# A change to a kernel

A Trainium2 kernel in Tile. Each change is traced through the code before it is run; then its result is given, and at the end why.

## The inputs

From the reference program:

~~~python
D_MODEL = 1024
BATCH = 1
SEQ = 256
DEPTH = 2
CHUNK = 64
Q_BLOCK = 128
A_HEADS = 8
A_HEAD_DIM = 64
A_WIDTH = A_HEADS * A_HEAD_DIM
IDX_HEADS = 8
IDX_DIM = 64
TOPK_MAX = 256
B_WIDTH = 512
B_GROUPS = 8
SHORT_CONV = 3
C_WIDTH = 512
POOL_WINDOWS = (2, 4, 8, 16)
C_GROUPS = len(POOL_WINDOWS)
C_GROUP_DIM = C_WIDTH // C_GROUPS
D_HEADS = 8
D_NOPE = 64
D_ROPE = 32
D_V = 64
Q_LORA = 384
KV_LORA = 256
ROPE_BASE = 10000.0
D_FF = 2816
FFN_CONV = 3
LN_EPS = 1e-5
RMS_EPS = 1e-6
DN_ALPHA = (2 * DEPTH) ** 0.25
DN_BETA = (8 * DEPTH) ** -0.25
NEG = -1e30
EVEN_SIZES = (A_WIDTH, A_WIDTH, A_WIDTH, IDX_HEADS * IDX_DIM, IDX_DIM, IDX_HEADS,
              B_WIDTH, B_WIDTH, B_WIDTH)
EVEN_IN = sum(EVEN_SIZES)
EVEN_OUT = A_WIDTH + B_WIDTH
ODD_SIZES = (C_WIDTH, Q_LORA, KV_LORA, D_ROPE)
ODD_IN = sum(ODD_SIZES)
ODD_OUT = C_WIDTH + D_HEADS * D_V
N_EVEN = (DEPTH + 1) // 2
N_ODD = DEPTH // 2
DEPTH_2 = 1
HEAD_DIM = 64
N_HEADS_SB = 8
N_HEADS_FOX = 8
N_HEADS_MOBA = 8
def setup_inputs(seed=0):
    out = dict(first_inputs(seed))
    for name, value in second_inputs(seed + 1).items():
        if name != "x":
            out[name + "_2"] = value
    return out
def setup_inputs(seed=0):
    import zlib
    import numpy as np
    out = dict(_drawn_inputs(seed))
    spreads = {}
    factors = {'ada_b': 3.943,
     'ln_mix_g': 3.239,
     'ln_mix_b': 2.726,
     'ln_ffn_g': 3.396,
     'ln_ffn_b': 3.044,
     'q_norm_g': 8.0,
     'w_uq': 3.067,
     'kv_norm_g': 8.0,
     'norm_mix_2': 4.403,
     'norm_mlp_2': 9.459,
     'norm_final_2': 7.376}
    for name, (base, spread) in spreads.items():
        noise = np.random.default_rng([zlib.crc32(name.encode()), seed]).standard_normal(out[name].shape)
        drawn = base * np.exp(spread * noise) if base else spread * noise
        out[name] = __import__('jax').numpy.asarray(drawn.astype(out[name].dtype))
    for name, factor in factors.items():
        out[name] = (out[name] * factor).astype(out[name].dtype)
    return out
~~~

## The kernel

This version passes the check below. Parts that the changes do not touch are left out, as marked.

~~~python
import math
from contextlib import ExitStack, nullcontext
import numpy as np
import concourse.bacc as _bacc
import concourse.bass as bass
import concourse.tile as tile
from concourse import mybir
from concourse._compat import with_exitstack
from concourse.bass_utils import run_bass_kernel_spmd
F32 = mybir.dt.float32
F32R = mybir.dt.float32r
AF = mybir.ActivationFunctionType
ALU = mybir.AluOpType
AX = mybir.AxisListType
P = 128
S = 256
D = 1024
KT = D // P
DFF = 2816
NFF = DFF // P
DFF2 = 4096
NFF2 = DFF2 // P
ALPHA = 4.0 ** 0.25
LN_EPS = 1e-5
RMS_EPS = 1e-6
NEG = -1e30
BIG = 1e33
SLOT = 2080
HALF = 1040
RAW_BUFS = 3
W_BUFS = 5
LAG = 3
AHEAD = 1
SLICES = [(0, 2), (2, 2), (4, 2), (6, 1), (7, 1)]
HOLD = 5
RES_AT = 4
SLAG = 1
FR = 0.8
EARLY = 1
START_HOLD = 1
PE_GATES = [(0, 2)]
XS = [((0, 0), (0, 0)), ((1, 1), (1, 0)), ((0, 0), (0, 0))]
SKIP = 1
HOLD_AT = 2
SK = [4, 4, 4, 4, 4]
PM_BUFS = 3
RATES = [2.5, 0.5, 1.0, 1.0, 0.5, 0.5]
VROWS = [("lmg", 16), ("lmb", 16), ("lfg", 16), ("lfb", 16), ("nm2", 8), ("nl2", 8),
         ("psc", 4), ("qng", 3), ("kvg", 2), ("ecw", 12)]
VOFF = {}
# ... lines 51 to 54 left out
NV = _o
def shape_constants():
# ... lines 57 to 60 left out
    def qk(fn):
        m = fn(q[:, None], q[None, :]).astype(np.float64)
        return np.concatenate([m[:P, :P], m[P:, :]], axis=1).astype(f)
# ... lines 64 to 72 left out
    pm = np.concatenate([past, full, past], axis=1)
    blk["pm01"] = pm.astype(f)
    blk["pmneg"] = np.where(pm, 0.0, NEG).astype(f)
    blk["ntail"] = -(k >= t).astype(f)
    blk["ntone"] = -np.ones((P, P), f)
    blk["tri"] = np.concatenate([(k <= t), full], axis=1).astype(f)
    sw = np.zeros((P, P), f)
# ... lines 80 to 103 left out
COFF, CARR = shape_constants()
NC = CARR.shape[1]
@with_exitstack
def tile_model(ctx: ExitStack, tc: tile.TileContext, I, consts_ap, out, stop=None):
    nc = tc.nc
    v, sc, te, gp = nc.vector, nc.scalar, nc.tensor, nc.gpsimd
    cpool = ctx.enter_context(tc.tile_pool(name="consts", bufs=1))
    state = ctx.enter_context(tc.tile_pool(name="state", bufs=1))
    ring = ctx.enter_context(tc.tile_pool(name="ring", bufs=W_BUFS))
    work = ctx.enter_context(tc.tile_pool(name="work", bufs=2))
    pacc = ctx.enter_context(tc.tile_pool(name="pacc", bufs=4, space=bass.MemoryType.PSUM))
    psc = ctx.enter_context(tc.tile_pool(name="psc", bufs=4, space=bass.MemoryType.PSUM))
    cnt = [0]
    def nm(s):
        cnt[0] += 1
        return f"{s}{cnt[0]}"
    ctile = cpool.tile([P, NC], F32, name="ctile")
    def C(n, a=0, b=None):
        o, w = COFF[n]
        return ctile[:, o + a:o + (w if b is None else b)]
    ident = C("ident")
    xr = state.tile([P, 2, D], F32, name="resid")
    vcol = cpool.tile([P, NV], F32, name="vcol")
    fcw = cpool.tile([P, 264], F32, name="fcw")
    cond = cpool.tile([P, KT], F32, name="cond")
    ones = cpool.tile([P, P], F32, name="ones")
    lneps = cpool.tile([P, 1], F32, name="lneps")
    rmseps = cpool.tile([P, 1], F32, name="rmseps")
    bfg = cpool.tile([8, 1], F32, name="bfg")
# ... lines 133 to 135 left out
    def flat(name, shape):
        a = I[name]
        nd = len(a.shape)
        s = " ".join(f"d{i}" for i in range(nd))
        return a.rearrange(f"{s} -> ({s})").rearrange("(r p) -> r p", p=P)
    hT = [state.tile([P, KT, S], F32R, name="hT_hi"), state.tile([P, KT, S], F32R, name="hT_lo")]
    def hpick(a, k):
        return hT[a][:, k, :]
# ... lines 144 to 146 left out
    def pump():
        rate[1] += rate[0]
        while rate[1] >= 1.0 and pending:
            rate[1] -= 1.0
            pending.pop(0)()
        if not pending:
            rate[1] = 0.0
    def drain_until(done):
        while pending and not done():
            pending.pop(0)()
    later = []
    held = {"n": 0, "skip": 0}
    def hold(n, skip=0, **ins):
        held.update(n=n, skip=skip, **ins)
    def behind(eng):
        ins = held.get(eng) if held["n"] and held["skip"] <= 0 else None
        return tc.issue_after(ins.ins) if ins is not None else nullcontext()
    def wload(src, kvsplit=False):
        a, b = src.shape[1], src.shape[2]
        raw = ring.tile([P, SLOT], F32, tag="raw", name=nm("raw"), bufs=RAW_BUFS)
# ... lines 167 to 169 left out
        for a0 in range(0, a, step):
            an = min(step, a - a0)
            r = raw[:, a0 * b:(a0 + an) * b]
            hi = ring.tile([P, HALF], F32R, tag="whi", name=nm("whi"))[:, :an * b]
            lo = ring.tile([P, HALF], F32R, tag="wlo", name=nm("wlo"))[:, :an * b]
# ... lines 175 to 196 left out
    def rows(ap2, k0, nk, c0, ncol):
        return ap2[k0 * P:(k0 + nk) * P, c0:c0 + ncol].rearrange("(k p) c -> p k c", p=P)
    def acc_tile():
        return pacc.tile([P, 512], F32, tag="acc", name=nm("acc"))
    def sc_tile():
        return psc.tile([P, 512], F32, tag="sc", name=nm("sc"))
    def mm3(out_ap, lhs, rhs, first, last):
        for n, (a, b) in enumerate(((0, 0), (0, 1), (1, 0))):
            te.matmul(out_ap, lhs(a), rhs(b), start=(first and n == 0),
                      stop=(last and n == 2), skip_group_check=True)
    def colproj(src2, c0, widths, xT, nk, evac, kc=4, pair=False):
        ncol = max(o + m for o, m in widths)
        banks = [acc_tile() for _ in range((len(widths) + 1) // 2)]
        for k0 in range(0, nk, kc):
            kn = min(kc, nk - k0)
            w = wload(rows(src2, k0, kn, c0, ncol))
            for j, (o, m) in enumerate(widths):
                ps = banks[j // 2][:m, (j % 2) * 256:(j % 2) * 256 + 256]
                for k in range(kn):
                    kk = k0 + k
                    mm3(ps, lambda i: w(i, k)[:, o:o + m], lambda i: xT[i][:, kk, :],
                        kk == 0 and j % 2 == 0, kk == nk - 1)
                if k0 + kn == nk and (j % 2 == 1 or j == len(widths) - 1):
                    if pair:
                        evac(j // 2, banks[j // 2])
                        continue
                    for i in range(j - j % 2, j + 1):
                        evac(i, banks[i // 2][:widths[i][1], (i % 2) * 256:(i % 2) * 256 + 256])
    def two(ps):
        return ps.rearrange("p (a b) -> p a b", a=2)
    def cols(n):
        return [(i * P, P) for i in range(n)]
    def rowproj(src2, c0, ncol, pick, order, evac, skew=0, spread=False):
        nh = ncol // 512
        kc = 2048 // ncol
        banks = [[sc_tile() if spread and t == 0 else acc_tile() for _ in range(nh)]
                 for t in range(2)]
        nk = len(order)
        ws = {}
        def mms(i, t, hs):
            kk = order[i]
            for n, (a, b) in enumerate(((0, 0), (0, 1), (1, 0))):
                for h in hs:
                    te.matmul(banks[t][h], pick(a, kk)[:, t * P:(t + 1) * P],
                              ws[i][0](b, ws[i][1])[:, h * 512:(h + 1) * 512],
                              start=(i == 0 and n == 0), stop=(i == nk - 1 and n == 2))
        tail = nk - skew
        for i in range(0, nk, kc):
            w = wload(rows(src2, order[i], kc, c0, ncol))
            for k in range(kc):
                ws[i + k] = (w, k)
            if i < tail:
                for t in range(2):
                    for k in range(kc):
                        mms(i + k, t, range(nh))
        if skew:
            for t in range(2):
                for h in range(nh):
                    for i in range(tail, nk):
                        mms(i, t, [h])
                    evac(t, h, banks[t][h])
        else:
            for t in range(2):
                for h in range(nh):
                    evac(t, h, banks[t][h])
    def split(hi, lo, src):
        return sc.copy(hi, src), v.tensor_tensor(lo, src, hi.bitcast(F32), ALU.subtract)
    last_hT = [None]
    RES = v
    ct = work.tile([P, P], F32, tag="vt", name="ct", bufs=1)
# ... lines 267 to 272 left out
    bcol = cpool.tile([P, 2, KT], F32, name="bcol")
    sc.copy(bcol[:, 0, :], ps[:, 8:16])
    sc.activation(bcol[:, 1, :], ps[:, 16:24], AF.Identity, bias=1.0)
    def V(n, i=0, w=1):
        return vcol[:, VOFF[n] + i:VOFF[n] + i + w]
    def load_vectors():
        vt = work.tile([P, P], F32, tag="vt", name="vt", bufs=1)
        for n, src in (("lmg", "ln_mix_g"), ("lmb", "ln_mix_b"), ("lfg", "ln_ffn_g"),
                       ("lfb", "ln_ffn_b"), ("nm2", "norm_mix_2"), ("nl2", "norm_mlp_2"),
                       ("psc", "pool_scale"), ("qng", "q_norm_g"), ("kvg", "kv_norm_g"),
                       ("ecw", "ev_conv_w")):
            f = flat(src, None)
            nc.sync.dma_start(vt[VOFF[n]:VOFF[n] + f.shape[0], :], f)
        ps = sc_tile()
        te.transpose(ps[:, :NV], vt[:NV, :], ident[:NV, :NV])
        v.tensor_copy(vcol, ps[:, :NV])
    with tc.tile_pool(name="blk1", bufs=1) as b1:
        accs = {}
        modcol = b1.tile([P, 2, 6, KT], F32, name="modcol")
        moddone = set()
        def mod_chunk(l, p, k, eng):
            def go():
                if k == 0:
                    acc = b1.tile([P, D], F32, tag="macc", name=nm("macc"), bufs=2)
                    gp.memset(acc, 0.0)
                    nc.sync.dma_start(acc[0:1, :], I["ada_b"][l:l + 1, p * D:(p + 1) * D])
                    accs[l, p] = acc
                acc = accs[l, p]
                w = b1.tile([P, D], F32, tag="ada", name=nm("ada"), bufs=3)
                nc.sync.dma_start(w, I["ada_w"][l, k * P:(k + 1) * P, p * D:(p + 1) * D])
                eng.scalar_tensor_tensor(acc, w, cond[:, k:k + 1], acc, ALU.mult, ALU.add)
                if k == KT - 1:
                    finish(l, p)
            return go
        gates = {}
        def finish(l, p):
            acc = accs.pop((l, p))
            if p in (2, 5):
                g = b1.tile([P, D], F32, tag="gate", name=nm("gate"))
# ... lines 312 to 325 left out
        def gate_chunk(l, p, h, k):
            def go():
                c0 = p * D + h * 512
                if k == 0:
                    accs[l, p, h] = pacc.tile([P, 512], F32, tag="acc", name=nm("gacc"))
                ps = accs[l, p, h]
                if k in (0, 4):
                    brow = accs[l, p] = b1.tile([1, 256], F32, tag="brow", name=nm("brow"))
                    nc.sync.dma_start(brow, I["ada_b"][l:l + 1, c0 + k * 64:c0 + k * 64 + 256])
                w = b1.tile([P, D], F32, tag="ada", name=nm("ada"), bufs=3)
# ... lines 336 to 344 left out
                if k == KT - 2:
                    if (l, p) not in gates:
                        gates[l, p] = b1.tile([P, D], F32, tag="gate", name=nm("gate"))
# ... lines 348 to 351 left out
        def queue_mod(l, p, eng):
            if (l, p) in PE_GATES:
                for h in range(2):
                    for k in range(0, KT, 2):
                        pending.append(gate_chunk(l, p, h, k))
                return
            for k in range(KT):
                pending.append(mod_chunk(l, p, k, eng))
        def need(l, p):
            drain_until(lambda: (l, p) in moddone)
        def to_hT(xh, A, B):
# ... lines 363 to 367 left out
            for fp in range(KT // 2):
                ps = banks[fp]
                hf = work.tile([P, 2, S], F32, tag="hf", name=nm("hf"))
# ... lines 371 to 385 left out
        def stats_half(st, s, h):
            v.bn_stats(st[:, h, :], s[:, h * 512:(h + 1) * 512])
        def norm_rows(s, st, eps, ms, into=None, apply=True, on_act=(0, 0), sq=None):
            mv = None if sq is not None else work.tile([P, 2], F32, tag="bmv", name=nm("bmv"))
            if sq is None:
                v.bn_aggr(mv, st)
            rs = work.tile([P, 1], F32, tag="brs", name=nm("brs"))
# ... lines 393 to 395 left out
            elif ms:
                m2 = work.tile([P, 1], F32, tag="bm2", name=nm("bm2"))
# ... lines 398 to 403 left out
            if ms:
                xh = into if into is not None else work.tile([P, D], F32, tag="xh", name=nm("xh"))
            if not apply:
                return xh, rs
            if any(on_act) and not ms:
                nb = work.tile([P, 1], F32, tag="bm2", name=nm("bnb"))
# ... lines 410 to 423 left out
        def new_stats():
            return work.tile([P, 2, 6], F32, tag="bst", name=nm("bst"))
        def mod_AB(l, psh, psc_, g, b):
            A = b1.tile([P, KT], F32, tag="mA", name=nm("mA"), bufs=2)
            B = b1.tile([P, KT], F32, tag="mB", name=nm("mB"), bufs=2)
            s1 = modcol[:, l, psc_, :]
            if g is None:
                v.tensor_scalar(A, s1, 1.0, None, ALU.add)
                return A, modcol[:, l, psh, :]
            v.scalar_tensor_tensor(A, s1, 1.0, g, ALU.add, ALU.mult)
            v.scalar_tensor_tensor(B, s1, 1.0, b, ALU.add, ALU.mult)
            v.tensor_tensor(B, B, modcol[:, l, psh, :], ALU.add)
            return A, B
        def bcast(name, l):
            t = b1.tile([P, D], F32, tag="lnrow", name=nm("lnrow"))
            with tc.issue_after(last_dma[0].ins):
                nc.sync.dma_start(t, I[name][l].partition_broadcast(P))
            return t
        class Block1Out:
            def __init__(self, G, gname, bname, l, alpha, last=None):
                self.G, self.alpha, self.last = G, alpha, last
                self.g, self.b, self.l = gname, bname, l
                self.s = [work.tile([P, D], F32, tag="xh", name=nm("xh")) for _ in range(2)]
                self.st = [new_stats() for _ in range(2)]
                self.xh = [None, None]
            def evac(self, t, h, ps):
# ... lines 450 to 453 left out
                if h == 1:
                    if self.last is None:
                        self.xh[t] = norm_rows(self.s[t], self.st[t], lneps, False, on_act=XS[0][t])
                    else:
                        g, b = self.last
                        mv, rs = self.rstd(t)
                        sq = work.tile([P, 2], F32, tag="bsq", name=nm("bsq"))
# ... lines 461 to 470 left out
            def rstd(self, t):
                mv = work.tile([P, 2], F32, tag="bmv", name=nm("bmv"))
                v.bn_aggr(mv, self.st[t])
                rs = work.tile([P, 1], F32, tag="brs", name=nm("brs"))
                sc.activation(rs, mv[:, 1:2], AF.Sqrt, bias=lneps)
                v.reciprocal(rs, rs)
                return mv, rs
            def residual(self):
                with tc.issue_after(last_hT[0].ins):
                    self.residual_now()
            def residual_now(self):
                g = bcast(self.g, self.l)
                for t in range(2):
                    RES.scalar_tensor_tensor(xr[:, t, :], self.xh[t], self.alpha, g, ALU.mult, ALU.mult)
                b = bcast(self.b, self.l)
                for t in range(2):
                    RES.scalar_tensor_tensor(xr[:, t, :], b, self.alpha, xr[:, t, :], ALU.mult, ALU.add)
        def softmax_rows(ap, L, act=False):
            nmx = ap.tile([P, 2], F32, tag="nmx", name=nm("nmx"), bufs=4)
            sums = ap.tile([P, 2], F32, tag="sums", name=nm("sums"), bufs=4)
            Pm = ap.tile([P, 384], F32, tag="Pm", name=nm("Pm"), bufs=PM_BUFS)
# ... lines 492 to 502 left out
        def probs_T(ap, Pm):
            pt = sc_tile()
            for b in range(3):
                te.transpose(pt[:, b * P:(b + 1) * P], Pm[:, b * P:(b + 1) * P], ident)
            PT = ap.tile([P, 384], F32, tag="PT", name=nm("PT"), bufs=2)
            sc.copy(PT, pt[:, :384])
            return PT
        def pv(o, h, vt_, PT):
            r = o[(h % 2) * 64:(h % 2) * 64 + 64, :]
            te.matmul(r[:, 0:S], vt_[:, 0, h * 64:(h + 1) * 64], PT[:, 0:S], start=True, stop=False,
                      skip_group_check=True)
            te.matmul(r[:, P:S], vt_[:, 1, h * 64:(h + 1) * 64], PT[:, S:384], start=False,
                      stop=True, skip_group_check=True)
        def scores(h, qT, kz):
            s = sc_tile()
            for t, c in ((0, slice(0, P)), (1, slice(P, 384))):
                te.matmul(s[:, c], qT[:, h // 2, t * P:(t + 1) * P], kz[:, h, 0:(t + 1) * P],
                          start=True, stop=True, skip_group_check=True)
            return s
        def attn_pairs(ap, logits, vt_, yT, f0, act=False):
            o = None
            Pm = {}
            for h in range(8 + LAG):
                if h < 8:
                    Pm[h] = softmax_rows(ap, logits(h), act)
                h -= LAG
                if h < 0:
                    continue
                if h % 2 == 0:
                    o = sc_tile()
                pv(o, h, vt_, probs_T(ap, Pm.pop(h)))
                if h % 2 == 1:
                    f = f0 + h // 2
                    sc.copy(yT[0][:, f, :], o[:, :S])
                    v.tensor_tensor(yT[1][:, f, :], o[:, :S], yT[0][:, f, :].bitcast(F32),
                                    ALU.subtract)
        def new_kz(ap, tag="kz", bufs=1):
            kz = ap.tile([P, 8, S], F32, tag=tag, name=nm(tag), bufs=bufs)
            k2 = kz.rearrange("p (a two) s -> p two a s", two=2)
            gp.memset(k2[64:128, 0], 0.0)
            gp.memset(k2[0:64, 1], 0.0)
            return kz
        def kz_evac(kz):
            k4 = kz.rearrange("p (a b two) s -> p a two b s", b=2, two=2)
            def ev(j, ps):
                sc.copy(k4[0:64, j, 0], two(ps)[0:64])
                sc.copy(k4[64:128, j, 1], two(ps)[64:128])
            return ev
        def q_evac(qT, scale):
            def ev(j, ps):
                sc.activation(qT[:, 2 * j:2 * j + 2, :], two(ps), AF.Copy, scale=scale)
            return ev
        def start(ap, w, qT, kz, qi, ev_ki):
            banks = [acc_tile() for _ in range(4)] + [sc_tile() for _ in range(3)]
            xT = ap.tile([P, KT, S], F32, tag="yT0", name="xT")
            accs0 = [b1.tile([P, D], F32, tag="macc", name=nm("macc"), bufs=2) for _ in range(2)]
            accs0 = [a.rearrange("p (two c) -> p two c", two=2) for a in accs0]
            def acc_of(f0, n):
                return accs0[f0 // 4][:, :, (f0 % 4) * P:(f0 % 4 + n) * P]
            spare = [0]
            def ada_tile():
                spare[0] += 1
                i = (spare[0] - 1) % 6
                if i < 3:
                    return b1.tile([P, D], F32, tag="ada", name=nm("ada"), bufs=3)
                if i == 3:
                    return ap.tile([P, 2, 512], F32, tag="vt_", name=nm("ada")).rearrange(
                        "p a b -> p (a b)")
                if i == 4:
                    return ap.tile([P, 4, S], F32, tag="ycv", name=nm("ada")).rearrange(
                        "p a b -> p (a b)")
                return ap.tile([P, KT, S], F32, tag="yT1", name=nm("ada")).rearrange(
# ... lines 575 to 590 left out
            def prep(f0, nf):
# ... lines 592 to 596 left out
                AB = b1.tile([P, 4], F32, tag="AB", name=nm("AB"), bufs=2)
                v.reduce_sum(AB[:, :2 * nf], ps[:, :2 * nf * P].rearrange("p (a b) -> p a b", b=P),
                             AX.X)
                AB = AB[:, :2 * nf].rearrange("p (a b) -> p a b", a=2)
                v.tensor_tensor(AB, AB, bcol[:, :, f0:f0 + nf], ALU.add)
                hf = work.tile([P, 2, S], F32, tag="hf", name=nm("hf"))
# ... lines 603 to 605 left out
                return split(hT[0][:, f0:f0 + nf, :], hT[1][:, f0:f0 + nf, :], hf[:, :nf, :])
            def load(f0, nf, ins):
                if START_HOLD:
                    hold(100, dve=ins[1], act=ins[0])
                ws = [wload(rows(w, f0, nf, 0, D)), wload(rows(w, f0, nf, 1536, 584))]
                hold(0)
                return ws
            def mms(f0, nf, ws):
                out = []
                for k in range(nf):
                    kk = f0 + k
                    for j in range(13):
                        wj, o = (ws[0], j * P) if j < 8 else (ws[1], (j - 8) * P)
                        m = P if j < 12 else 72
                        out.append((banks[j // 2][:m, (j % 2) * S:(j % 2) * S + S], wj, k, o, m, kk,
                                    kk == 0 and j % 2 == 0))
                return out
            def run(ms):
                for ps, wj, k, o, m, kk, first in ms:
                    mm3(ps, lambda i: wj(i, k)[:, o:o + m], lambda i: hT[i][:, kk, :], first,
                        kk == KT - 1)
# ... lines 627 to 657 left out
        def even_mixer(G):
            w = I["ev_w_in"][0]
            with tc.tile_pool(name="even", bufs=1) as ap:
                qi = ap.tile([P, 4, S], F32, tag="qi", name="qi")
                kiz = ap.tile([P, 2, S], F32, name="kiz")
                wiT = ap.tile([8, S], F32, name="wiT")
                ws = ap.tile([P, 2, 8], F32, name="ws")
                qT = ap.tile([P, 4, S], F32, name="qT")
# ... lines 666 to 668 left out
                def ev_ki(ps):
                    sc.copy(kiz[0:64, 0, :], ps[0:64, :])
                    sc.copy(kiz[64:128, 1, :], ps[0:64, :])
                    sc.copy(wiT, ps[64:72, :])
# ... lines 673 to 680 left out
                score = ap.tile([P, 384], F32, name="score")
                qs = ((0, slice(0, P)), (1, slice(P, 384)))
                for h in range(8):
# ... lines 684 to 688 left out
                    rel = ap.tile([P, 384], F32, tag="L", name=nm("rel"), bufs=2)
# ... lines 690 to 697 left out
                left = ap.tile([P, 384], F32, name="left")
                for t, c in qs:
                    for r in range(8):
                        src = score if r == 0 else left
                        m8 = ap.tile([P, 8], F32, tag="m8", name=nm("m8"), bufs=2)
                        v.max(m8, src[:, c])
                        v.match_replace(left[:, c], m8, src[:, c], -3e38)
                dm = ap.tile([P, 384], F32, name="dm")
                v.tensor_tensor(dm, left, score, ALU.is_equal)
                v.scalar_tensor_tensor(dm, dm, BIG, C("adist"), ALU.mult, ALU.add)
                yT = [ap.tile([P, 8, S], F32R, tag=f"yT{i}", name=nm("yT")) for i in range(2)]
                vt_ = ap.tile([P, 2, 512], F32, tag="vt_", name="vt_")
                rowproj(w, 1024, 512, hpick, range(KT), lambda t, h, ps: sc.copy(vt_[:, t, :], ps))
                def logits(h):
                    s = scores(h, qT, kz)
                    L = ap.tile([P, 384], F32, tag="L", name=nm("L"), bufs=2)
                    v.scalar_tensor_tensor(L, dm, -(2.0 ** -(h + 1)), s[:, :384], ALU.mult, ALU.add)
                    return L
                attn_pairs(ap, logits, vt_, yT, 0, True)
                cx = ap.tile([P, 4, S], F32, tag="qi", name="cx")
                y = ap.tile([P, 4, S], F32, tag="ycv", name="ycv")
                def ev_cx(j2, ps):
                    c = slice(2 * j2, 2 * j2 + 2)
                    v.tensor_tensor(cx[:, c, :], two(ps), cx[:, c, :], ALU.mult)
                    for j in (2 * j2, 2 * j2 + 1):
                        sc.activation(y[:, j, :], cx[:, j, :], AF.Copy, scale=V("ecw", 8 + j))
                        v.scalar_tensor_tensor(y[:, j, 1:], cx[:, j, :S - 1], V("ecw", 4 + j),
                                               y[:, j, 1:], ALU.mult, ALU.add)
                        v.scalar_tensor_tensor(y[:, j, 2:], cx[:, j, :S - 2], V("ecw", j),
                                               y[:, j, 2:], ALU.mult, ALU.add)
                def ev_b(j2, ps):
                    c = slice(2 * j2, 2 * j2 + 2)
                    f = slice(4 + 2 * j2, 6 + 2 * j2)
                    v.tensor_tensor(y[:, c, :], two(ps), y[:, c, :], ALU.mult)
                    split(yT[0][:, f, :], yT[1][:, f, :], y[:, c, :])
# ... lines 733 to 740 left out
        def odd_mixer(G):
            w = I["od_w_in"][0]
            with tc.tile_pool(name="odd", bufs=1) as ap:
                lat = ap.tile([P, 5, S], F32, tag="lat", name="lat")
                kh = ap.tile([96, 8, S], F32, name="kh")
                qh = ap.tile([96, 8, S], F32, name="qh")
                kr = ap.tile([96, S], F32, name="kr")
                ln_ = [ap.tile([P, 5, S], F32R, tag=f"latn{i}", name=nm("latn")) for i in range(2)]
                ssq = sc_tile()
                def ev_lat(j0):
                    def ev(j, ps):
                        kk = j0 + j
                        sc.copy(lat[:, kk, :], ps)
                        sq = ap.tile([P, S], F32, tag="ptmp", name=nm("latsq"), bufs=3)
                        sc.activation(sq, ps, AF.Square)
                        i = 0 if kk < 3 else 1
                        te.matmul(ssq[:, i * S:(i + 1) * S], ones, sq, start=(kk == 0),
                                  stop=(kk in (2, 4)), skip_group_check=True)
                    return ev
                colproj(w, 512, cols(3), hT, KT, ev_lat(0))
                def ev_kv(j, ps):
                    if j < 2:
                        ev_lat(3)(j, ps)
                    else:
                        sc.copy(kr[64:96, :], ps[64:96, :])
                colproj(w, 896, [(0, P), (P, P), (192, 96)], hT, KT, ev_kv)
                rb = ap.tile([P, 2, S], F32, name="rb")
# ... lines 768 to 777 left out
                def rope(dst, src):
                    ps = sc_tile()
                    te.matmul(ps[:96, :S], C("swap", 0, 96)[:96], src[0:96, :], start=True, stop=True)
                    t1 = ap.tile([P, S], F32, tag="ptmp", name=nm("rope1"), bufs=3)
                    v.tensor_tensor(t1[64:96], ps[64:96, :S], C("sin")[64:96], ALU.mult)
                    t2 = ap.tile([P, S], F32, tag="ptmp", name=nm("rope2"), bufs=3)
                    v.tensor_tensor(t2[64:96], src[64:96, :], C("cos")[64:96], ALU.mult)
                    v.tensor_tensor(dst, t1[64:96], t2[64:96], ALU.add)
# ... lines 786 to 788 left out
                yc = [ap.tile([P, 4, S], F32R, name=nm("yc")) for i in range(2)]
                pw = ap.tile([P, 4, P], F32, name="poolw")
                nc.sync.dma_start(pw, I["pool_w"][0].rearrange("g c d -> c g d"))
                def ev_u(j, ps):
                    u = ap.tile([P, S], F32, tag="u", name=nm("u"), bufs=2)
                    sc.copy(u, ps)
                    cur = u
                    for i in range(j + 1):
                        sh = 1 << i
                        nx = ap.tile([P, S], F32, tag="ptmp", name=nm("ptmp"), bufs=3)
# ... lines 799 to 812 left out
                def ev_q(j0):
                    def ev(j, ps):
                        sc.copy(qh[:, j0 + j, :], ps)
                        rope(qh[64:96, j0 + j, :], qh[:, j0 + j, :])
                    return ev
# ... lines 818 to 829 left out
                vt_ = ap.tile([P, 5, S], F32, tag="lat", name="vt_o").rearrange("p a b -> p (a b)")
# ... lines 831 to 838 left out
                def logits(h):
                    s = sc_tile()
                    for t, c in ((0, slice(0, P)), (1, slice(P, 384))):
                        te.matmul(s[:, c], qh[:, h, t * P:(t + 1) * P], kh[:, h, 0:(t + 1) * P],
                                  start=True, stop=True, skip_group_check=True)
                    L = ap.tile([P, 384], F32, tag="L", name=nm("L"), bufs=2)
                    v.scalar_tensor_tensor(L, s[:, :384], 96 ** -0.5, C("adm"), ALU.mult, ALU.add)
                    return L
                yd = [ap.tile([P, 5, S], F32R, tag=f"latn{i}", name=nm("yd")) for i in range(2)]
# ... lines 848 to 854 left out
        def ffn(l, G_of, alpha):
            wu = I["ffn_w_up"][l]
            with tc.tile_pool(name="ffn", bufs=1) as fp:
                hid = [fp.tile([P, NFF, S], F32R, name=nm("hid")) for _ in range(2)]
                last = None
                if l == 1:
                    last = [fp.tile([P, D], F32, name=nm("lastrow")) for _ in range(2)]
                    for t_, n_ in zip(last, ("ln_ffn_g", "ln_ffn_b")):
                        sc.dma_start(t_, I[n_][l].partition_broadcast(P))
                def conv(ps2, j0):
                    uu = fp.tile([P, 2, S], F32, tag="cu", name=nm("cu"), bufs=3)
                    for i in range(2):
                        j, u, ps = j0 + i, uu[:, i, :], ps2[:, i * S:(i + 1) * S]
                        wc = [fcw[:, (l * 3 + k) * 44 + j:(l * 3 + k) * 44 + j + 1] for k in range(3)]
                        sc.activation(u, ps, AF.Copy, scale=wc[2])
                        v.scalar_tensor_tensor(u[:, 1:], ps[:, :S - 1], wc[1], u[:, 1:], ALU.mult,
                                               ALU.add)
                        v.scalar_tensor_tensor(u[:, 2:], ps[:, :S - 2], wc[0], u[:, 2:], ALU.mult,
                                               ALU.add)
                    return uu
                for cp in range(NFF // 2):
                    vals = []
                    def ev_val(_, ps):
                        vals.append(conv(ps, 2 * cp))
                    def ev_gate(_, ps):
                        u = conv(ps, NFF + 2 * cp)
                        sc.activation(u, u, AF.Silu)
                        v.tensor_tensor(u, u, vals[0], ALU.mult)
                        c = slice(2 * cp, 2 * cp + 2)
                        split(hid[0][:, c, :], hid[1][:, c, :], u)
                    colproj(wu, cp * 256, cols(2), hT, KT, ev_val, kc=8, pair=True)
                    colproj(wu, DFF + cp * 256, cols(2), hT, KT, ev_gate, kc=8, pair=True)
                rate[0] = RATES[3 * l + 2]
                need(l, 5)
# ... lines 889 to 891 left out
        def setup_rest():
            nc.sync.dma_start(ctile[:, P:], consts_ap[:, P:])
            fv = work.tile([P, D], F32, tag="xh", name="fv")[:88, :384].rearrange(
# ... lines 895 to 898 left out
            for t in range(3):
                ps = sc_tile()
                te.transpose(ps[:, :88], fv[:, t, :], ident[:88, :88])
                v.tensor_copy(fcw[:, t * 88:(t + 1) * 88], ps[:, :88])
# ... lines 903 to 905 left out
        def dump():
            for t in range(2):
                nc.sync.dma_start(out[t * P:(t + 1) * P, :], xr[:, t, :])
        for l in range(2):
# ... lines 910 to 914 left out
            A, B = mod_AB(l, 3, 4, V("lmg", 8 * l, 8), V("lmb", 8 * l, 8))
            to_hT(bo.xh, A, B)
            later.append([RES_AT, bo.residual])
            if stop == f"mix{l}":
                dump()
# ... lines 920 to 926 left out
            if l == 0:
                need(1, 1)
                need(1, 0)
                A, B = mod_AB(1, 0, 1, V("lfg", 0, 8), V("lfb", 0, 8))
                to_hT(bo.xh, A, B)
                later.append([RES_AT, bo.residual])
            else:
                to_hT(bo.xh, V("nm2", 0, 8), None)
# ... lines 935 to 939 left out
    with tc.tile_pool(name="blk2", bufs=1) as bp:
        br = [bp.tile([P, 12, S], F32R, name=nm("br")) for _ in range(2)]
        with tc.tile_pool(name="att2", bufs=2) as ap:
            def qkv(base, scale, extra=None):
                qT = ap.tile([P, 4, S], F32, tag="qT2", name=nm("qT2"))
                kz = new_kz(ap, bufs=2)
                vt_ = ap.tile([P, 2, 512], F32, tag="vt2", name=nm("vt2"))
                ev = q_evac(qT, scale)
                if extra is None:
                    colproj(w, base, cols(4), hT, KT, ev, pair=True)
                else:
                    def ev2(j, ps):
                        if j == 2:
                            extra(ps[:, :S])
                        else:
                            ev(j, ps)
                    colproj(w, base - 8, [(8 + i * P, P) for i in range(4)] + [(0, P)], hT, KT, ev2,
                            pair=True)
                colproj(w, base + 512, cols(4), hT, KT, kz_evac(kz), pair=True)
                rowproj(w, base + 1024, 512, hpick, range(KT), lambda t, h, ps: sc.copy(vt_[:, t, :], ps))
                return qT, kz, vt_
            qT, kz, vt_ = qkv(0, 0.125)
            zs, sps = {}, {}
            def stick_a(h):
                z = zs[h] = sc_tile()
                te.matmul(z[:, 0:S], kz[:, h, 0:P], qT[:, h // 2, :], start=True, stop=False,
                          skip_group_check=True)
                te.matmul(z[:, S:384], kz[:, h, P:S], qT[:, h // 2, P:S], start=False, stop=True,
                          skip_group_check=True)
                a = sps[h] = ap.tile([P, 384], F32, tag="L", name=nm("sa"), bufs=2)
                e = ap.tile([P, 384], F32, tag="Pm", name=nm("se"), bufs=PM_BUFS)
                sc.activation(a, z[:, :384], AF.Abs)
                sc.activation(e, a, AF.Exp, scale=-1.0)
                sc.activation(e, e, AF.Ln, bias=1.0)
                v.scalar_tensor_tensor(a, z[:, :384], 0.0, e, ALU.max, ALU.add)
                v.tensor_tensor(a, a, C("pm01"), ALU.mult)
            def stick_b(h):
                z, a = zs.pop(h), sps.pop(h)
                te.matmul(z[:, 0:S], C("ntail"), a[:, 0:S], start=False, stop=False,
                          skip_group_check=True)
                te.matmul(z[:, S:384], C("ntail"), a[:, S:384], start=False, stop=False,
                          skip_group_check=True)
                te.matmul(z[:, P:S], C("ntone"), a[:, S:384], start=False, stop=True,
                          skip_group_check=True)
                e2 = ap.tile([P, 384], F32, tag="PT", name=nm("PT"))
                v.tensor_tensor(e2, z[:, :384], C("pmneg"), ALU.add)
                sc.activation(e2, e2, AF.Exp)
                return e2
            o = None
            for h in range(8 + SLAG):
                if h < 8:
                    stick_a(h)
                h -= SLAG
                if h < 0:
                    continue
                e2 = stick_b(h)
                if h % 2 == 0:
                    o = sc_tile()
                pv(o, h, vt_, e2)
                if h % 2 == 1:
                    f = h // 2
                    sc.copy(br[0][:, f, :], o[:, :S])
                    v.tensor_tensor(br[1][:, f, :], o[:, :S], br[0][:, f, :].bitcast(F32),
                                    ALU.subtract)
            ls = bp.tile([8, S], F32, name="ls")
            la = bp.tile([8, S], F32, name="la")
            def ev_f(ps):
                sc.activation(ls, ps[0:8, :], AF.Identity, bias=bfg)
                sc.activation(la, ls, AF.Abs)
                sc.activation(la, la, AF.Exp, scale=-1.0)
                sc.activation(la, la, AF.Ln, bias=1.0)
                v.scalar_tensor_tensor(ls, ls, 0.0, la, ALU.min, ALU.subtract)
            qT, kz, vt_ = qkv(3080, 0.125, ev_f)
            def logits_c(h):
                s = scores(h, qT, kz)
                L = ap.tile([P, 384], F32, tag="L", name=nm("L"), bufs=2)
                v.scalar_tensor_tensor(L, C("cdist"), -(2.0 ** -(h + 1)), s[:, :384], ALU.mult,
                                       ALU.add)
                return L
            attn_pairs(ap, logits_c, vt_, br, 8)
            lsT = bp.tile([P, 2, 8], F32, name="lsT")
            cq = bp.tile([P, 2, 8], F32, name="cq")
            ps = sc_tile()
            for t in range(2):
                te.transpose(ps[:, t * 8:(t + 1) * 8], ls[:, t * P:(t + 1) * P], ident[:8, :8])
            sc.copy(lsT, ps[:, :16].rearrange("p (a b) -> p a b", a=2))
            ps = sc_tile()
            te.matmul(ps[:, 0:8], C("tri", 0, P), lsT[:, 0, :], start=True, stop=True,
                      skip_group_check=True)
            te.matmul(ps[:, 8:16], ones, lsT[:, 0, :], start=False, stop=False, skip_group_check=True)
            te.matmul(ps[:, 8:16], C("tri", 0, P), lsT[:, 1, :], start=False, stop=True,
                      skip_group_check=True)
            sc.copy(cq, ps[:, :16].rearrange("p (a b) -> p a b", a=2))
            qT, kz, vt_ = qkv(1536, 0.125)
            def logits_b(h):
                cb = sc_tile()
                te.matmul(cb[:, 0:S], lsT[:, 0, h:h + 1].to_broadcast([P, P]), C("tri"), start=True,
                          stop=False, skip_group_check=True)
                te.matmul(cb[:, P:S], lsT[:, 1, h:h + 1].to_broadcast([P, P]), C("tri", 0, P),
                          start=False, stop=True, skip_group_check=True)
                cm = ap.tile([P, 384], F32, tag="cbm", name=nm("cbm"))
                v.tensor_tensor(cm[:, 0:P], C("cm", 0, P), cb[:, 0:P], ALU.subtract)
                v.tensor_tensor(cm[:, P:384], C("cm", P, 384), cb[:, 0:S], ALU.subtract)
                s = scores(h, qT, kz)
                L = ap.tile([P, 384], F32, tag="L", name=nm("L"), bufs=2)
                for t, c in ((0, slice(0, P)), (1, slice(P, 384))):
                    v.scalar_tensor_tensor(L[:, c], s[:, c], cq[:, t, h:h + 1], cm[:, c], ALU.add,
                                           ALU.add)
                return L
            attn_pairs(ap, logits_b, vt_, br, 4)
        with tc.tile_pool(name="mix2", bufs=1) as mp:
            mT = [mp.tile([P, KT, S], F32R, name=nm("mT")) for _ in range(2)]
            for dg in range(2):
                mx = bp.tile([P, 4, S], F32, tag="mx", name=nm("mx"))
                for n in (0, 2, 1):
                    gt = bp.tile([P, 4, S], F32, tag="gt", name=nm("gt"), bufs=2)
                    def ev_g(j, ps):
                        sc.activation(gt[:, 2 * j:2 * j + 2, :], two(ps), AF.Sigmoid)
                    def ev_l(j, ps):
                        c = slice(2 * j, 2 * j + 2)
                        f = slice(4 * dg + 2 * j, 4 * dg + 2 * j + 2)
                        if n == 0:
                            v.tensor_tensor(mx[:, c, :], two(ps), gt[:, c, :], ALU.mult)
                        else:
                            v.tensor_tensor(gt[:, c, :], two(ps), gt[:, c, :], ALU.mult)
                            v.tensor_tensor(mx[:, c, :], mx[:, c, :], gt[:, c, :], ALU.add)
                        if n == 1:
                            split(mT[0][:, f, :], mT[1][:, f, :], mx[:, c, :])
                    colproj(w, 4616 + n * D + dg * 512, cols(4), hT, KT, ev_g, pair=True)
                    colproj(I["w_branch_2"][0, n], dg * 512, cols(4),
                            [t[:, 4 * n:4 * n + 4, :] for t in br], 4, ev_l, pair=True)
            def ev_o(t, h, ps):
                c = slice(h * 512, (h + 1) * 512)
                v.tensor_tensor(xr[:, t, c], ps, xr[:, t, c], ALU.add)
                if h == 0:
                    st2[t] = new_stats()
                stats_half(st2[t], xr[:, t, :], h)
                if h == 1:
                    xh2[t] = norm_rows(xr[:, t, :], st2[t], rmseps, True, on_act=XS[2][t])
# ... lines 1079 to 1083 left out
    with tc.tile_pool(name="mlp2", bufs=1) as fp:
        hid = [fp.tile([P, NFF2, S], F32R, name=nm("hid2")) for _ in range(2)]
        gfin = fp.tile([P, D], F32, name="gfin")
        sc.dma_start(gfin, I["norm_final_2"].partition_broadcast(P))
        for cp in range(NFF2 // 4):
            def ev_up(j, ps):
                c = slice(4 * cp + 2 * j, 4 * cp + 2 * j + 2)
                u = fp.tile([P, 2, S], F32, tag="cu", name=nm("cu"), bufs=3)
                sc.activation(u, two(ps), AF.Relu)
                v.tensor_tensor(u, u, u, ALU.mult)
                split(hid[0][:, c, :], hid[1][:, c, :], u)
            colproj(I["w_up_2"][0], cp * 512, cols(4), hT, KT, ev_up, pair=True)
        def ev_d(t, h, ps):
            c = slice(h * 512, (h + 1) * 512)
            v.tensor_tensor(xr[:, t, c], ps, xr[:, t, c], ALU.add)
            if h == 0:
                st2[t] = new_stats()
            stats_half(st2[t], xr[:, t, :], h)
            if h == 1:
                xh, rs = norm_rows(xr[:, t, :], st2[t], rmseps, True, apply=False)
                for q in range(2):
                    c = slice(q * 512, (q + 1) * 512)
                    v.scalar_tensor_tensor(xh[:, c], xr[:, t, c], rs, gfin[:, c], ALU.mult, ALU.mult)
                    nc.sync.dma_start(out[t * P:(t + 1) * P, c], xh[:, c])
        rowproj(I["w_down_2"][0], 0, D, lambda a, k: hid[a][:, k, :], range(NFF2), ev_d, SK[4], True)
def build(nc, names_shapes, stop=None):
    aps = {}
    for n, (shape, dt) in names_shapes.items():
        aps[n] = nc.dram_tensor(f"in_{n}_dram", list(shape), dt, kind="ExternalInput").ap()
    cap = nc.dram_tensor("in_consts_dram", list(CARR.shape), F32, kind="ExternalInput").ap()
    out = nc.dram_tensor("out_0_dram", [1, S, D], F32, kind="ExternalOutput").ap()
    with tile.TileContext(nc) as tc:
        tile_model(tc, aps, cap, out[0], stop)
def kernel(**inputs):
    nc = _bacc.Bacc("TRN2", target_bir_lowering=False, num_devices=1)
    arrays = {f"in_{n}_dram": np.ascontiguousarray(a) for n, a in inputs.items()}
    build(nc, {n: (np.asarray(a).shape, mybir.dt.from_np(np.asarray(a).dtype))
               for n, a in inputs.items()})
    arrays["in_consts_dram"] = CARR
    r = run_bass_kernel_spmd(nc, [arrays], core_ids=[0])
    return r.results[0]["out_0_dram"]
~~~

## The check

Each version is built for the chip and then run in the instruction-level simulator with its race detector on. The run must end, and the outputs must be finite and agree with the reference within bounds. A version can fail by a data race, a semaphore race, a deadlock, NaN or inf, wrong values, a read of memory that it has not written, or a refusal by the build. The simulator fills memory that was never written with NaN and refuses most reads of bytes that still belong to an earlier tile. Tile gives a tile its slot at its first write; tiles of one tag take their slots in the order in which the code first writes them, while other ready work may be reordered; a deadlock over slots is found when the kernel is built.

## Change 1, to the kernel above

~~~diff
--- before.py
+++ after.py
@@ -42,6 +42,7 @@
 XS = [((0, 0), (0, 0)), ((1, 1), (1, 0)), ((0, 0), (0, 0))]
 SKIP = 1
 HOLD_AT = 2
+MOBA_FIRST = 1
 SK = [4, 4, 4, 4, 4]
 PM_BUFS = 3
 RATES = [2.5, 0.5, 1.0, 1.0, 0.5, 0.5]
@@ -958,55 +959,66 @@
                 colproj(w, base + 512, cols(4), hT, KT, kz_evac(kz), pair=True)
                 rowproj(w, base + 1024, 512, hpick, range(KT), lambda t, h, ps: sc.copy(vt_[:, t, :], ps))
                 return qT, kz, vt_
-            qT, kz, vt_ = qkv(0, 0.125)
-            zs, sps = {}, {}
-            def stick_a(h):
-                z = zs[h] = sc_tile()
-                te.matmul(z[:, 0:S], kz[:, h, 0:P], qT[:, h // 2, :], start=True, stop=False,
-                          skip_group_check=True)
-                te.matmul(z[:, S:384], kz[:, h, P:S], qT[:, h // 2, P:S], start=False, stop=True,
-                          skip_group_check=True)
-                a = sps[h] = ap.tile([P, 384], F32, tag="L", name=nm("sa"), bufs=2)
-                e = ap.tile([P, 384], F32, tag="Pm", name=nm("se"), bufs=PM_BUFS)
-                sc.activation(a, z[:, :384], AF.Abs)
-                sc.activation(e, a, AF.Exp, scale=-1.0)
-                sc.activation(e, e, AF.Ln, bias=1.0)
-                v.scalar_tensor_tensor(a, z[:, :384], 0.0, e, ALU.max, ALU.add)
-                v.tensor_tensor(a, a, C("pm01"), ALU.mult)
-            def stick_b(h):
-                z, a = zs.pop(h), sps.pop(h)
-                te.matmul(z[:, 0:S], C("ntail"), a[:, 0:S], start=False, stop=False,
-                          skip_group_check=True)
-                te.matmul(z[:, S:384], C("ntail"), a[:, S:384], start=False, stop=False,
-                          skip_group_check=True)
-                te.matmul(z[:, P:S], C("ntone"), a[:, S:384], start=False, stop=True,
-                          skip_group_check=True)
-                e2 = ap.tile([P, 384], F32, tag="PT", name=nm("PT"))
-                v.tensor_tensor(e2, z[:, :384], C("pmneg"), ALU.add)
-                sc.activation(e2, e2, AF.Exp)
-                return e2
-            o = None
-            for h in range(8 + SLAG):
-                if h < 8:
-                    stick_a(h)
-                h -= SLAG
-                if h < 0:
-                    continue
-                e2 = stick_b(h)
-                if h % 2 == 0:
+            def after(ins):
+                return tc.issue_after(ins.ins)
+            def stick():
+                qT, kz, vt_ = qkv(0, 0.125)
+                zs, sps, exps = [], [], []
+                for g in range(2):
+                    zz = ap.tile([P, 4, 384], F32, tag="zz", name=nm("zz"), bufs=2)
+                    a = bp.tile([P, 4, 384], F32, tag="gt", name=nm("sa"), bufs=2)
+                    for i in range(4):
+                        h = 4 * g + i
+                        z = sc_tile()
+                        te.matmul(z[:, 0:S], kz[:, h, 0:P], qT[:, h // 2, :], start=True, stop=False,
+                                  skip_group_check=True)
+                        te.matmul(z[:, S:384], kz[:, h, P:S], qT[:, h // 2, P:S], start=False,
+                                  stop=True, skip_group_check=True)
+                        v.tensor_tensor(zz[:, i, :], z[:, :384], C("pmneg"), ALU.add)
+                    for c in (slice(0, 2), slice(2, 4)):
+                        sc.activation(a[:, c, :], zz[:, c, :], AF.Abs)
+                        exps.append(sc.activation(a[:, c, :], a[:, c, :], AF.Exp, scale=-1.0))
+                    zs.append(zz)
+                    sps.append(a)
+                lns = []
+                for g in range(2):
+                    a, zz = sps[g], zs[g]
+                    for c in (slice(0, 2), slice(2, 4)):
+                        with after(exps[-1]):
+                            lns.append(sc.activation(a[:, c, :], a[:, c, :], AF.Ln, bias=1.0))
+                        v.scalar_tensor_tensor(a[:, c, :], zz[:, c, :], 0.0, a[:, c, :], ALU.max,
+                                               ALU.add)
+                for hp in range(4):
+                    f = hp
                     o = sc_tile()
-                pv(o, h, vt_, e2)
-                if h % 2 == 1:
-                    f = h // 2
+                    zz, a = zs[hp // 2], sps[hp // 2]
+                    for i in range(2 * hp % 4, 2 * hp % 4 + 2):
+                        z = sc_tile()
+                        te.matmul(z[:, 0:S], C("ntail"), a[:, i, 0:S], start=True, stop=False,
+                                  skip_group_check=True)
+                        te.matmul(z[:, S:384], C("ntail"), a[:, i, S:384], start=False, stop=False,
+                                  skip_group_check=True)
+                        te.matmul(z[:, P:S], C("ntone"), a[:, i, S:384], start=False, stop=True,
+                                  skip_group_check=True)
+                        v.tensor_tensor(zz[:, i, :], z[:, :384], zz[:, i, :], ALU.add)
+                    c = slice(2 * hp % 4, 2 * hp % 4 + 2)
+                    with after(lns[-1]):
+                        sc.activation(zz[:, c, :], zz[:, c, :], AF.Exp)
+                    for h in (2 * hp, 2 * hp + 1):
+                        pv(o, h, vt_, zz[:, h % 4, :])
                     sc.copy(br[0][:, f, :], o[:, :S])
                     v.tensor_tensor(br[1][:, f, :], o[:, :S], br[0][:, f, :].bitcast(F32),
                                     ALU.subtract)
+                return lns
+            if not MOBA_FIRST:
+                stick()
             ls = bp.tile([8, S], F32, name="ls")
             la = bp.tile([8, S], F32, name="la")
             def ev_f(ps):
                 sc.activation(ls, ps[0:8, :], AF.Identity, bias=bfg)
                 sc.activation(la, ls, AF.Abs)
                 sc.activation(la, la, AF.Exp, scale=-1.0)
+            def f_tail():
                 sc.activation(la, la, AF.Ln, bias=1.0)
                 v.scalar_tensor_tensor(ls, ls, 0.0, la, ALU.min, ALU.subtract)
             qT, kz, vt_ = qkv(3080, 0.125, ev_f)
@@ -1017,6 +1029,12 @@
                                        ALU.add)
                 return L
             attn_pairs(ap, logits_c, vt_, br, 8)
+            if MOBA_FIRST:
+                lns = stick()
+                with after(lns[-1]):
+                    f_tail()
+            else:
+                f_tail()
             lsT = bp.tile([P, 2, 8], F32, name="lsT")
             cq = bp.tile([P, 2, 8], F32, name="cq")
             ps = sc_tile()
@@ -1052,7 +1070,7 @@
             for dg in range(2):
                 mx = bp.tile([P, 4, S], F32, tag="mx", name=nm("mx"))
                 for n in (0, 2, 1):
-                    gt = bp.tile([P, 4, S], F32, tag="gt", name=nm("gt"), bufs=2)
+                    gt = bp.tile([P, 4, 384], F32, tag="gt", name=nm("gt"), bufs=2)[:, :, :S]
                     def ev_g(j, ps):
                         sc.activation(gt[:, 2 * j:2 * j + 2, :], two(ps), AF.Sigmoid)
                     def ev_l(j, ps):
~~~

### Trace

1. The hunks in order.
 - `MOBA_FIRST = 1`: a new Python constant, read at two places.
 - The stick section becomes `stick()`: new tag `zz` `[P, 4, 384]` with `bufs=2` in pool `att2`; `sa` moves from `att2` tag `L` to `bp` tag `gt` as `[P, 4, 384]`; the stick uses of `Pm` and `PT` go; PSUM tag `sc` now holds raw scores, then tail sums, then `o`.
 - `ev_f` loses its `Ln` and its final min/subtract, which move to `f_tail`.
 - After `attn_pairs(ap, logits_c, vt_, br, 8)`, `stick()` then `f_tail()` are called.
 - The mixing `gt` widens to `[P, 4, 384]`, sliced to `[:, :, :S]`.

2. Names. `stick` reads `qkv`, `w`, `br`, `bp`, `ap`, `C` and `after`, all outer names. `w` is already needed by `qkv` and its assignment lies in left-out lines. `qT, kz, vt_` become locals of `stick`; the outer ones are reassigned by `qkv(3080, ...)` before `logits_c` and by `qkv(1536, ...)` before `logits_b`. No read meets an unset name.

3. Does the masking survive the loss of `pm01`? `zz = z + pmneg`: a masked element is about -1e30. `Abs` gives 1e30, `Exp` with scale -1 gives 0, `Ln` with bias 1 gives 0, and max(-1e30, 0) + 0 = 0, which is the old product with 0. An unmasked element gives max(z, 0) + ln(1 + exp(-|z|)), as before. Finite and equal.

4. The PSUM group in the second half, first trip hp=0, i=0: `start=True` over columns 0:256 clears the bank's bits and writes; columns 256:384 find clear bits and overwrite; `ntone` adds onto 128:256, whose bits are set. The Trainium skill's PSUM page gives exactly that clear-then-overwrite behaviour. Then `zz[:, i, :]` receives tail plus the masked score. The old code accumulated onto the score in PSUM; the sum is the same. The last trip is hp=3, slices 2 and 3 of `zs[1]`, heads 6 and 7: `h % 4` is 2 and 3. The middle trip hp=1 uses slices 2 and 3 of `zs[0]`. Indices agree.

5. Can the `sc` slots lock? In each hp, `o` is called before two `z`, but takes its slot at the first `pv`, after both `z` are written. Each `z` is freed by the VectorE add, which waits on nothing that `o` owns. Four slots serve three tiles. The first half writes four `z` per g, each freed by one add. No cycle closes.

6. Does `after(exps[-1])` build a cycle? `exps[-1]` is the last Exp of g=1. It needs `zz` and `sa` of g=1, the second slots of `bufs=2` tags, and both slots are free at the start of `stick`. The Ln of g=0 waits for it, and nothing of g=1's Exp waits for a Ln. `lns[-1]` needs only its own Exp; the final Exp over `zz` and `f_tail` follow it. The edges run one way on ScalarE.

7. `ls` and `la`: `ev_f` writes `ls`, then `la` through Abs and Exp. `f_tail` reads both before the transposes of `ls` are traced, so the readers of `ls` depend on the tail's write. `br` frames: stick writes 0..3, `logits_c` 8..11, `logits_b` 4..7, all before the mixing.

8. Operand rules. `zz[:, c, :]` is `[P, 2, 384]` in SBUF, with the same partitions on input and output; the VectorE adds have one PSUM input (`z`) and one SBUF input; the `scalar_tensor_tensor` has two SBUF inputs starting in the same quadrant. The matmul operands `a[:, i, ...]` and `zz[:, h % 4, :]` have one contiguous free run. All legal.

9. Does SBUF still hold the tiles? `zz` adds 2 × 4 × 384 × 4 = 12288 bytes per partition. `gt` goes from 2 × 4096 to 2 × 6144, adding 4096. Growth is 16384 bytes and no tag leaves: `L`, `Pm` and `PT` are still used by `attn_pairs`. A sum is needed.

10. Pools open throughout, printed tiles only.
 - `ring`: 3 × 8320 + 5 × 4160 + 5 × 4160 = 66560.
 - `state`: `resid` 8192, `hT` 2 × 8192, total 24576.
 - `work`: `vt` 512, `hf` 2 × 2048, `xh` 2 × 4096, and `bmv`, `brs`, `bm2`, `bst`, `bsq` about 448 padded, total 13248.
 - `consts` without `ctile`: `vcol` 416, `fcw` 1056, `ones` 512, `bcol` 64, four small tiles 128, total 2176.
 - `ctile` from used widths: ident 128, adist, cdist, adm, cm, pm01, pmneg 384 each, ntail and ntone 128 each, tri 256, sin and cos 256 each, swap 128: 3584 columns, 14336 bytes.
 - Sum 120896. `shape_constants` is partly left out, so further entries can only raise it.

11. `blk2` after the change: `br` 2 × 12288 = 24576, `ls` and `la` 2048, `lsT` and `cq` 128, `mx` 4096, `gt` 12288: 43136.
 `att2` after: `qT2` 8192, `kz` 16384, `vt2` 8192, `zz` 12288, `L` 3072, `Pm` 4608, `PT` 3072, `cbm` 3072, `nmx` and `sums` 256: 59136.
 Total 120896 + 43136 + 59136 = 223168 bytes.

12. Against what limit? The Trainium skill's SBUF page gives 224 KiB active less 16 KiB of DMA-descriptor scratch, about 208 KiB = 212992 bytes. The total is over by 10176. Before the change it is 206784, which fits with 6208 left.

13. Is the count inflated? Test it on the passing code's other peak. `blk1`: `modcol` 384, `macc` 8192, `ada` 12288, `gate` 4096, `brow` 1024, `lnrow` 4096, `AB`, `mA`, `mB` 192: 30272. `odd`: `lat` 5120, `kh` and `qh` 16384, `kr` 1024, `latn` 10240, `ptmp` 3072, `rb` 2048, `yc` 8192, `poolw` 2048, `u` 2048, `L` 3072, `Pm` 4608, `PT` 3072, small 256: 61184. With the base: 212352, just under 212992. The count therefore agrees with a passing kernel packed to that limit.

14. Could lifetimes rescue it? `mx` is first written only after `att2` closes. Leaving it out still gives 219072. Leaving out `cbm`, first written in `logits_b` after `zz` is finished, gives 216000, still 3008 over. `gt` cannot be left out, since `sa` makes it live beside `zz`, `kz` and the rest.

15. Weighing. Arithmetic, PSUM flags, slot order and ScalarE edges all close. The space sum does not: 16384 bytes are added where about 6 KiB were free, and allocation is met at build, before anything runs. The remaining doubt is the exact limit, since the total would fit under 224 KiB without the scratch reservation. The forecast is a build refusal for lack of SBUF space in `att2`/`blk2`.

Verdict before the run: the build refuses it (chance of passing: 12 in 100).

### Result

The version was refused by the build.

~~~text
ValueError: Not enough space for pool "att2" with 57.75 kb per partition, max_allocated=0 in MemoryType.SB. There was 47.46875 kb per partition left
  Pool allocated at kernel.py:943
  line 1138, in kernel: build(nc, {n: (np.asarray(a).shape, mybir.dt.from_np(np.asarray(a).dtype))
  line 1134, in build: tile_model(tc, aps, cap, out[0], stop)
~~~

## Trying a fix

Steps 11 and 12 found this: "att2" wants 57.75 KiB, exactly the counted 59136 bytes, against 47.46875 KiB, 48608 bytes. `zz` and the wider `gt` overfill it. A repair must supply 10528 bytes from late tiles and spare buffers, keeping the batched stick.

~~~diff
--- before.py
+++ after.py
@@ -945,5 +945,5 @@
                 qT = ap.tile([P, 4, S], F32, tag="qT2", name=nm("qT2"))
                 kz = new_kz(ap, bufs=2)
-                vt_ = ap.tile([P, 2, 512], F32, tag="vt2", name=nm("vt2"))
+                vt_ = ap.tile([P, 2, 512], F32, tag="vt2", name=nm("vt2"), bufs=1)
                 ev = q_evac(qT, scale)
                 if extra is None:
@@ -1056,5 +1056,5 @@
                 te.matmul(cb[:, P:S], lsT[:, 1, h:h + 1].to_broadcast([P, P]), C("tri", 0, P),
                           start=False, stop=True, skip_group_check=True)
-                cm = ap.tile([P, 384], F32, tag="cbm", name=nm("cbm"))
+                cm = bp.tile([P, 384], F32, tag="gt", name=nm("cbm"), bufs=2)
                 v.tensor_tensor(cm[:, 0:P], C("cm", 0, P), cb[:, 0:P], ALU.subtract)
                 v.tensor_tensor(cm[:, P:384], C("cm", P, 384), cb[:, 0:S], ALU.subtract)
@@ -1069,5 +1069,5 @@
             mT = [mp.tile([P, KT, S], F32R, name=nm("mT")) for _ in range(2)]
             for dg in range(2):
-                mx = bp.tile([P, 4, S], F32, tag="mx", name=nm("mx"))
+                mx = mp.tile([P, 4, S], F32, tag="mx", name=nm("mx"))
                 for n in (0, 2, 1):
                     gt = bp.tile([P, 4, 384], F32, tag="gt", name=nm("gt"), bufs=2)[:, :, :S]
~~~

One `vt2` slot saves 4096 bytes and `cbm` in the slots of `gt` saves 3072, so "att2" asks 51968. Moving `mx` to "mix2" raises the room to 52704, leaving 736. The new slot waits all point at earlier uses: `pv` of the previous section, the tail matmuls of `stick`, and the last `cm`. None closes a cycle. The main risk is a fault in the batched stick that the build refusal hid. Chance of passing: 86 in 100.

The patched version passed the check.

The run confirms that the three edits together make the pools fit and that the batched `stick` passes; no hunk was tested alone, and the patched version was not run on a chip. The patch cures the fault for the check. It gives up the second `vt2` slot, so copies of the next V wait for the previous section's `pv`, and `mx` now waits for "att2" bytes. One `qT2` slot instead would save as much.

## Why change 1 failed

The rule comes from the message and from the language: slots of a tag are sized to its largest tile, and a pool must fit whole into what the pools open around it leave. Before the change no `zz` existed, `sa` used the `L` slots that `attn_pairs` needs anyway, and `gt` held four rows of `S` columns, so both pools fitted.

On a chip. The build refuses this version, so no program exists and nothing reaches a chip.

The trace in hindsight. Steps 9 to 12 decided it, and the cause is right. Step 11's `att2` sum of 59136 equals the message's 57.75 kb exactly.

Step 10 is false in "about 448 padded": the printed tags `bmv`, `brs`, `bm2`, `bst` and `bsq` come to 64 + 64 + 64 + 128 + 64 = 384. The base is then 120832, and step 11's "223168" becomes 223104. Step 12's "over by 10176" becomes 10112; the message's shortfall is 10528. The same 64 bytes carry on: step 12's "206784" becomes 206720 and its "6208 left" becomes 6272, where the message's figures give 52704 - 46848 = 5856; step 13's "212352" becomes 212288; step 14's "219072", "216000" and "3008 over" become 219008, 215936 and 2944.

Part of the 416 bytes between likely sits in left-out lines, on which step 10's `ctile` width also rests. The doubt about the limit is settled far enough: the build refused. Step 14's lifetime question is settled too: the message charges `att2` whole. The patched version passed, which bears out the steps that found the arithmetic, PSUM flags, slots and ScalarE edges sound, as far as the check sees them.

To carry over. When a change adds a tag to a pool, or widens a tag or gives it more slots there or in a pool still open around it, add the tags of all the pools open together in bytes, each tag as its slots times its largest tile, against the memory, and check whether any old tag really disappears.
